# A change to a kernel

A Trainium2 kernel in raw Bass. Each change is traced through the code before it is run; then its result is given, and at the end why.

## The inputs

From the reference program:

~~~python
D_MODEL = 1024
BATCH = 1
SEQ = 256
DEPTH = 2
EPS = 1e-6
A_GROUPS = 4
A_GROUP_DIM = 128
A_CHUNK = 128
A_WIDTH = A_GROUPS * A_GROUP_DIM
B_WINDOWS = (2, 4, 8, 16)
B_GROUPS = 4
B_GROUP_DIM = 128
B_WIDTH = B_GROUPS * B_GROUP_DIM
C_HEADS = 8
C_HEAD = 64
C_WIDTH = C_HEADS * C_HEAD
C_DECAY_LORA = 64
C_AAA_LORA = 64
C_GATE_LORA = 128
C_LORA = C_DECAY_LORA + C_AAA_LORA + C_GATE_LORA
C_PROJ = 3 * C_WIDTH + C_LORA
C_GN_EPS = 64e-5
D_HEADS = 8
D_HEAD = 64
D_WIDTH = D_HEADS * D_HEAD
D_GROUPS = 2
D_STATE = 128
D_CONV = 4
D_CHUNK = 128
D_CONV_DIM = D_WIDTH + 2 * D_GROUPS * D_STATE
N_BRANCH = 4
BRANCH_WIDTH = 512
IN_SPLITS = (2 * A_WIDTH, B_WIDTH, C_PROJ, D_WIDTH, D_CONV_DIM, D_HEADS, N_BRANCH * D_MODEL)
IN_DIM = sum(IN_SPLITS)
D_FF = 3584
N_EXPERTS = 8
TOP_K = 2
N_DENSE = (DEPTH + 1) // 2
N_MOE = DEPTH // 2
kernel_name = 'hybrid_gated_4mixer_moe_trunk'
F32 = jnp.float32
~~~

The reference program's inputs, by name, type and shape:

~~~text
x: float32 [1, 256, 1024]
norm_mix_g: float32 [2, 1024]
w_in: float32 [2, 1024, 8968]
a_ln_g: float32 [2, 512]
a_ln_b: float32 [2, 512]
a_w_s: float32 [2, 4, 128, 128]
a_b_s: float32 [2, 4, 128]
b_w_pool: float32 [2, 4, 128, 128]
b_scale: float32 [2, 512]
c_mix: float32 [2, 1792]
c_w0: float32 [2, 512]
c_w2: float32 [2, 64, 512]
c_a0: float32 [2, 512]
c_a2: float32 [2, 64, 512]
c_g2: float32 [2, 128, 512]
c_k_k: float32 [2, 512]
c_k_a: float32 [2, 512]
c_r_k: float32 [2, 8, 64]
c_ln_g: float32 [2, 512]
c_ln_b: float32 [2, 512]
d_conv_w: float32 [2, 4, 1024]
d_conv_b: float32 [2, 1024]
d_dt_bias: float32 [2, 8]
d_a_log: float32 [2, 8]
d_skip: float32 [2, 8]
d_norm_g: float32 [2, 512]
w_branch: float32 [2, 4, 512, 1024]
w_out: float32 [2, 1024, 1024]
norm_ffn_g: float32 [2, 1024]
ffn_w_gate: float32 [1, 1024, 3584]
ffn_w_up: float32 [1, 1024, 3584]
ffn_w_down: float32 [1, 3584, 1024]
moe_router: float32 [1, 1024, 8]
moe_w_gate: float32 [1, 8, 1024, 3584]
moe_w_up: float32 [1, 8, 1024, 3584]
moe_w_down: float32 [1, 8, 3584, 1024]
norm_final_g: float32 [1024]
~~~

## The kernel

This version passes the check below. Parts that the changes do not touch are left out, as marked.

~~~python
from contextlib import ExitStack
import concourse.bass as bass
from concourse import mybir
F32 = mybir.dt.float32
F32R = mybir.dt.float32r
ALU = mybir.AluOpType
ACT = mybir.ActivationFunctionType
AX_X = mybir.AxisListType.X
P = 128
T = 256
D = 1024
DT = D // P
L = 2
# ... lines 14 to 17 left out
H = 8
HEADS = [0, 2, 4, 6, 1, 3, 5, 7]
S_ORDER = [0, 4, 1, 5, 2, 6, 3, 7]
CT = 14
# ... lines 22 to 28 left out
FLOOR = 1e-24
# ... lines 30 to 67 left out
CC_LIST = [("ones", T), ("eps", 1), ("gn_eps", 1), ("ident", P), ("heads", P), ("strict_up", P), ("incl_up", P), ("low2", P), ("up2", P),
           ("off", LEVELS * P), ("slots", CAP), ("slot", 1), ("count", 4 * T), ("reset", 4 * T), ("sel", H * P)]
EARLY = 16
CC, _n = {}, 0
for _name, _k in CC_LIST:
    CC[_name] = _n
    _n += _k
NCC = _n
N_KEPT = CC["count"]
# ... lines 77 to 83 left out
NREP = 3 * 512
M_USES = ([("norm1", 0), ("dt", 1), ("cb", 2), ("xt0", 3), ("xt1", 0), ("bt", 1), ("dtT", 2)]
          + [(f"row{i}", (3 + i) % 4) for i in range(4)]
          + [("st", 3), ("yd0", 0), ("yd1", 1), ("a0", 2), ("a1", 3), ("dn", 0), ("b0", 1), ("b1", 2)]
          + [("cw0", 3), ("cw1", 0), ("ca0", 1), ("ca1", 2), ("cg0", 3), ("cg1", 0), ("ss", 1),
# ... lines 89 to 102 left out
M_USES += [("mu0", 2), ("mu1", 3), ("va", 0), ("vr0", 1), ("vr1", 2)]
# ... lines 104 to 110 left out
def bank_plan(uses):
    total, plan = [0] * 4, {}
    for stage, bank in uses:
        total[bank] += 1
        assert stage not in plan
        plan[stage] = (bank, total[bank])
# ... lines 117 to 124 left out
def trunk(nc, x_in, stream, pp_in, cc_in, sw_in, rep_in, out):
    with ExitStack() as ctx:
        def sb(name, shape):
            return ctx.enter_context(nc.sbuf_tensor(name, shape, F32))
        def sem(name):
            return ctx.enter_context(nc.semaphore(name))
        x = sb("x", [P, DT, T])
        h_at = -(-nc.sbuf_base // 32) * 32
        h = sb("h", [P, DT, T])
        h_high = ctx.enter_context(nc.sbuf_tensor("h_high", [P, DT, T], F32R))
        ring_at = -(-nc.sbuf_base // 32) * 32
# ... lines 136 to 142 stand in the diff
        rstd = sb("rstd", [P, T])
        rms = sb("rms", [P, T])
        small = sb("small", [P, 256])
        arena_at = -(-nc.sbuf_base // 32) * 32
        arena = sb("arena", [P, 31336])
# ... lines 148 to 154 left out
        def tiles(at, n, w=T):
            return area(at, n * w).rearrange("p (n t) -> p n t", n=n)
        def const(name, n=P):
            return cc[:, CC[name]:CC[name] + n]
        def par(l, name, j=0, rows=P):
            return pp[0:rows, l, PP[name] + j:PP[name] + j + 1]
        def block_half(ap, v, odd):
            return ap.rearrange("p s (m two b) -> p s m two b", two=2, b=2 << v)[:, :, :, odd, :]
        def in_block(v, rows=slice(0, P)):
            at = CC["off"] + (v - 1) % LEVELS * P
            return cc[rows, at:at + 64]
        def over(ap, n):
            return ap.unsqueeze(1).to_broadcast([ap.shape[0], n, ap.shape[1]])
        def along(ap, w):
            return ap.unsqueeze(2).to_broadcast([ap.shape[0], ap.shape[1], w])
        ident, ones, heads = const("ident"), const("ones"), const("heads")
# ... lines 171 to 176 left out
        zc = tiles(4096, CT, T + 1)
# ... lines 178 to 187 left out
        ahead = small[:, 120:122]
# ... lines 189 to 215 left out
        gg = tiles(11816, 4)
        oo = tiles(6144, 4)
        kept = small[:, 128:128 + L * CT].rearrange("p (l j) -> p l j", l=L)
        w_log, c_sum, aa, kk = (tiles(20072 + i * 1024, 4) for i in range(4))
# ... lines 220 to 226 stand in the diff
        mg = [tiles(12840, 2), tiles(13352, 2), h[:, 4:6, :], h[:, 6:8, :]]
        mg_low = [part("mg_low0", 12840, [2, T]), part("mg_low1", 13352, [2, T])]
        mg_low += [nc.alloc_sbuf_tensor_at(f"mg_low{i}", [P, 2, T], F32R, offset=h_at + 4 * 512 * i) for i in (2, 3)]
        mg_high = part("mg_high", 15976, [DT, T])
# ... lines 231 to 261 left out
        tok_scale, tok_rms, slot_scale = small[:, 44:46], small[:, 46:48], small[0:CAP, 48:50]
        restart = small[:, 64:80]
        comb_tok = small[:, 82:100].rearrange("p (c e) -> p c e", c=NCH)
        place_tok = small[:, 100:118].rearrange("p (c e) -> p c e", c=NCH)
# ... lines 266 to 288 left out
        v_seq = sem("v_seq")
# ... lines 290 to 292 left out
        S = {n: sem(n) for n in (
# ... lines 294 to 296 left out
            "cum_ready e_ready kr_ready krsq ss_ready ss_sqrt rk_ready ab_ready x_ready "
            "s0_ready cent osq yc_ready gated b_done logits_top probs comb_ready xg_ready scale_ready chosen_ready htok_high_ready htok_low_ready slot_ready back_turned y_low_out rows_in rows_ready rows_turned crow_filled h_again "
           "zg_scaled gu_scaled out_ready counted htok_done flag_ready put_ready back_ready "
            "later_ready sc_later_ready by_head_ready spread_ready sr_ready vr_ready reset_ready y_high_ready y_low_ready mg_high_ready mg_low_ready y_half hg_filled weights_filled hg_high_ready hg_ready silu_tok hid_ready hid_turned eu_high_ready eu_ready y_ready zeroed back_filled back_drained h_split h_split_high gu_part").split()}
# ... lines 301 to 304 left out
        def m_free(eng, l, stage):
            bank, n = M_PLAN[stage]
            if l * M_TOTAL[bank] + n > 1:
                eng.wait_ge(m_drained[bank], l * M_TOTAL[bank] + n - 1)
# ... lines 309 to 318 left out
        def mb(stage):
            return mbank[M_PLAN[stage][0]]
# ... lines 321 to 353 left out
        class Count:
            def __init__(self, eng, own):
                self.eng, self.own, self.n = eng, own, {}
            def add(self, ins, s):
                ins.then_inc(s, 1)
                self.n[id(s)] = self.n.get(id(s), 0) + 1
            def step(self, ins, s=None):
                s = s or self.own
                self.add(ins, s)
                self.eng.wait_ge(s, self.n[id(s)])
        block = ctx.enter_context(nc.Block())
        @block.sync
        def _(sp):
            first = CC["ident"]
            sp.dma_start(cc[:, 0:first], cc_in[:, 0:first]).then_inc(consts_in, 16)
# ... lines 369 to 371 left out
            for s in range(RING):
                sp.dma_start(ring[:, s, :], stream[s]).then_inc(landed[s], 16)
                if s == 1:
                    sp.dma_start(sw[:, :], sw_in[0]).then_inc(layer_sw_in, 16)
                    sp.dma_start(cc[:, first:N_KEPT], cc_in[:, first:N_KEPT]).then_inc(all_consts_in, 16)
                    counts = cc_in[:, CC["count"]:CC["count"] + 4 * T].rearrange("p (g t) -> p g t", g=4)
                    sp.dma_start(early[:, :, :], counts[:, :, 0:EARLY]).then_inc(all_consts_in, 16)
                    sp.dma_start(rep[:, :], rep_in[0]).then_inc(layer_in, 16)
# ... lines 380 to 396 left out
        def _(pe):
            pe.wait_ge(consts_in, 16)
            def mm(o, a, b, start=True, stop=True):
                return pe.matmul(o, a, b, start=start, stop=stop, skip_group_check=True)
# ... lines 401 to 407 left out
            def fill(l, stage, last):
                last.then_inc(m_filled[M_PLAN[stage][0]], 1)
            def feature_sum(l, stage, mat, src, n, scale=1):
                m_free(pe, l, stage)
                for j in range(n):
                    last = mm(mb(stage)[:, 0:T], mat, src[:, j, :], j == 0, j == n - 1)
                fill(l, stage, last)
            def two_banks(l, name, lhs, rhs):
                for i in range(2):
                    m_free(pe, l, f"{name}{i}")
                    for j in (2 * i, 2 * i + 1):
                        last = mm(mb(f"{name}{i}")[:, (j % 2) * T:(j % 2 + 1) * T], lhs(j), rhs(j))
                    fill(l, f"{name}{i}", last)
# ... lines 421 to 430 stand in the diff
                    last = pe.transpose(mb(stage)[:, i * P:(i + 1) * P], src, ident)
                fill(l, stage, last)
            def step_rows(l):
                pe.wait_ge(layer_sw_in, 16 * (l + 1))
                m_free(pe, l, "dt")
# ... lines 436 to 439 left out
                fill(l, "dt", last)
            def project(l, lo, hi):
                for n in range(lo, hi):
# ... lines 443 to 456 left out
                    if name == "v":
# ... lines 458 to 462 left out
                        for c in range(NCH):
                            for k in range(4):
                                tc = slice(c * P, (c + 1) * P)
# ... lines 466 to 487 left out
            def mixer_d_rows(l):
                pe.wait_ge(S["conv_silu"], l + 1)
                m_free(pe, l, "cb")
# ... lines 491 to 495 left out
                fill(l, "cb", last)
# ... lines 497 to 500 left out
                m_free(pe, l, "dtT")
                for i, src in enumerate((d_dt, d_cs)):
                    for c in range(NCH):
                        last = pe.transpose(mb("dtT")[:, (2 * i + c) * H:(2 * i + c + 1) * H], src[:, c * P:(c + 1) * P],
                                            ident[0:H, 0:H])
                fill(l, "dtT", last)
                for i in range(4):
                    m_free(pe, l, f"row{i}")
                    for j in range(2):
                        hd = 2 * i + j
                        last = mm(mb(f"row{i}")[:, j * T:(j + 1) * T], ident[0:H, hd:hd + 1].to_broadcast([H, P]), d_cs)
                    fill(l, f"row{i}", last)
# ... lines 513 to 522 left out
            def mixer_d_states(l):
                m_done(pe, l, "bt")
                pe.wait_ge(S["xde_ready"], l + 1)
                m_free(pe, l, "st")
                for g in range(2):
                    last = mm(mb("st")[:, g * T:(g + 1) * T], btok[:, g, :], xde[:, g * T:(g + 1) * T])
                fill(l, "st", last)
            def mixer_d_out(l, c):
                pe.wait_ge(S["mt_ready"], 2 * (NCH * l + c + 1))
                m_free(pe, l, f"yd{c}")
# ... lines 533 to 541 left out
                fill(l, f"yd{c}", last)
# ... lines 543 to 546 left out
            def mixer_a(l):
                pe.wait_ge(S["wm_ready"], l + 1)
                for c in range(NCH):
                    pe.wait_ge(S["vn_ready"], NCH * l + c + 1)
                    m_free(pe, l, f"a{c}")
# ... lines 552 to 554 left out
                    fill(l, f"a{c}", last)
            def mixer_b(l):
                pe.wait_ge(S["pooled"], l + 1)
                two_banks(l, "b", lambda j: sw[:, SW["pool"] + j * P:SW["pool"] + (j + 1) * P], lambda j: yB[:, j, :])
            def mixer_c(l):
                def side(point):
                    merge_quarters(l, *SIDE_AT[point])
                side("cw")
# ... lines 563 to 570 stand in the diff
                pe.wait_ge(S["by_head_ready"], 1)
                head_sums(l, "ss", tmp1)
                side("bo")
                pe.wait_ge(S["rk_ready"], l + 1)
                two_banks(l, "bo", lambda j: heads, lambda j: tmp2[:, j, :])
                for c in range(NCH):
                    turn(l, f"vt{c}", [zc[:, 8 + j, 1 + c * P:1 + (c + 1) * P] for j in range(4)])
                side("sr")
                pe.wait_ge(S["spread_ready"], l + 1)
                pe.wait_ge(S["sr_ready"], l + 1)
# ... lines 581 to 585 left out
                for c in range(NCH):
                    tc = slice(c * P, (c + 1) * P)
                    half = lambda hd: slice(64 * (hd % 2), 64 * (hd % 2) + 64)
                    for q in range(2):
                        m_free(pe, l, f"n{q}{c}")
                    for i in range(4):
                        for q in range(2):
                            hd = HEADS[4 * q + i]
                            last = mm(mb(f"n{q}{c}")[:, i * P:(i + 1) * P], ar[half(hd), hd // 2, c, 0, :], nb[half(hd), hd // 2, tc])
                            if i == 3:
                                fill(l, f"n{q}{c}", last)
                    for p in range(4):
                        two = S_ORDER[2 * p:2 * p + 2]
                        for slot in two:
                            m_free(pe, l, f"s{slot}{c}")
                        for i, src in enumerate((nb, ka)):
                            for slot in two:
                                hd, st_ = HEADS[slot], f"s{slot}{c}"
                                both = ar[half(hd), hd // 2, c, :, :].rearrange("p a t -> p (a t)")
                                last = mm(mb(st_)[:, i * T:(i + 1) * T], src[half(hd), hd // 2, tc], both)
                                if i:
                                    fill(l, st_, last)
                        if p:
                            side(f"s{p}{c}")
                    for v in range(LEVELS - 1):
# ... lines 611 to 618 left out
                        m_free(pe, l, f"t{v}{c}")
# ... lines 620 to 624 left out
                        fill(l, f"t{v}{c}", last)
                        pe.wait_ge(S["later_ready"], level)
                        m_free(pe, l, f"z{v}{c}")
                        for i in range(4):
                            last = pe.transpose(mb(f"z{v}{c}")[:, i * P:(i + 1) * P], later[:, 2 * i:2 * i + 2, :].rearrange("p s b -> p (s b)"), ident)
                        fill(l, f"z{v}{c}", last)
# ... lines 631 to 633 left out
                        for g in range(2):
                            m_free(pe, l, f"x{g}{v}{c}")
                        for i in range(4):
                            for g in range(2):
                                rows = slice(64 * g, 64 * g + 64)
                                last = mm(mb(f"x{g}{v}{c}")[:, i * 64:(i + 1) * 64], zz[rows, i, :], tp[rows, i, :])
                                if i == 3:
                                    fill(l, f"x{g}{v}{c}", last)
# ... lines 642 to 723 left out
                head_sums(l, "va", tiles(7696, 4))
                side("vr")
                pe.wait_ge(S["vr_ready"], l + 1)
# ... lines 727 to 908 left out
            def gather(pair, first=False):
# ... lines 910 to 918 left out
                for i in range(0, 4, some):
                    for src in (htok_high, htok_low):
                        if first:
                            pe.wait_ge(S["htok_high_ready"], i + 2)
                            pe.wait_ge(S["htok_low_ready"], 1 if i == 0 and src is htok_high else i + 2)
# ... lines 924 to 1092 left out
        def _(act):
# ... lines 1094 to 1097 left out
            gn_eps = cc[:, CC["gn_eps"]:CC["gn_eps"] + 1]
            def drain(l, stage, ins):
                q.add(ins, m_drained[M_PLAN[stage][0]])
            def norm(x_done, stage_filled, root, sq=sq, total=mbank[0]):
                A(small[:, 63:64], eps, ACT.Sqrt).then_inc(a_seq, 1)
# ... lines 1103 to 1108 left out
            def evacuate(l, units):
                for unit in units:
                    name, i = unit
                    act.wait_ge(chunks_used, unit_chunk(l, unit) + 1)
                    src = gb(unit)[:, :]
# ... lines 1114 to 1127 left out
                    else:
                        act.wait_ge(S["kept_ready"], 1)
                        for j in range(2):
                            q.add(A(zc[:, 2 * i + j, 1:T + 1], two[:, j, :], ACT.Copy, scale=kept[:, l, 2 * i + j:2 * i + j + 1]), S["zc_kept"])
                        continue
                    q.add(ins, g_drained[G_PLAN[unit][0]])
            def mixer_d_dt(l):
                act.wait_ge(S["dt_raw"], l + 1)
                q.step(A(d_abs, d_raw, ACT.Abs))
                q.step(A(d_abs, d_abs, ACT.Exp, scale=-1.0))
                q.step(A(ahead[0:H, 0:1], par(l, "a_log", rows=H), ACT.Exp))
                q.step(A(d_ln, d_abs, ACT.Ln, bias=1.0), S["dt_exp"])
            def mixer_d(l):
# ... lines 1141 to 1145 left out
                drain(l, "bt", A(btok[:, :, :], mb("bt")[:, 0:T].rearrange("p (g n) -> p g n", g=2), ACT.Copy))
                q.step(A(small[:, 63:64], eps, ACT.Exp))
# ... lines 1148 to 1155 left out
                drain(l, "st", A(st[:, :, :], mb("st")[:, :].rearrange("p (g n) -> p g n", g=2), ACT.Copy))
# ... lines 1157 to 1163 left out
                drain(l, "dn", A(rms[:, :], mb("dn")[:, 0:T], ACT.Sqrt, scale=1.0 / 512, bias=eps))
            def mixer_a(l):
                act.wait_ge(S["v_stats"], l + 1)
                q.add(A(small[:, 16:18], small[:, 16:18], ACT.Sqrt, bias=eps), S["v_std"])
            def mixer_b(l):
                for i in range(2):
                    filled(act, l, f"b{i}")
                    for j in range(2):
                        ins = A(yB[:, 2 * i + j, :], mb(f"b{i}")[:, j * T:(j + 1) * T], ACT.Copy, scale=par(l, "b_scale", 2 * i + j))
                        (q.add(ins, a_seq) if j == 0 else drain(l, f"b{i}", ins))
            def mixer_c(l):
# ... lines 1175 to 1179 left out
                q.add(A(zc[0:64, 12, 1:T + 1], zc[0:64, 12, 1:T + 1], ACT.Tanh), S["lora_ready"])
                q.add(A(zc[:, 13, 1:T + 1], zc[:, 13, 1:T + 1], ACT.Sigmoid), S["lora_ready"])
                side("cw")
                act.wait_ge(S["kr_ready"], l + 1)
                q.add(A(tmp1[:, :, :], kk[:, :, :], ACT.Square), S["krsq"])
                for name, dst, bias in (("cw", w_log, "w0"), ("ca", aa, "a0")):
                    for i in range(2):
                        filled(act, l, f"{name}{i}")
                        for j in range(2):
                            ins = A(dst[:, 2 * i + j, :], mb(f"{name}{i}")[:, j * T:(j + 1) * T], ACT.Sigmoid,
                                    bias=par(l, bias, 2 * i + j))
                            (q.add(ins, a_seq) if j == 0 else drain(l, f"{name}{i}", ins))
                for i in range(2):
                    filled(act, l, f"cg{i}")
                    drain(l, f"cg{i}", A(gg[:, 2 * i:2 * i + 2, :], mb(f"cg{i}")[:, :].rearrange("p (j t) -> p j t", j=2), ACT.Copy))
                act.wait_ge(S["cum_ready"], l + 1)
                q.add(A(e_in[:, :, :], c_sum[:, :, :], ACT.Exp), S["e_ready"])
                q.add(A(e_neg[:, :, :], c_sum[:, :, :], ACT.Exp, scale=-1.0), S["e_ready"])
                q.add(A(e_ex[:, :, :], w_log[:, :, :], ACT.Exp), S["e_ready"])
                q.add(A(small[:, 28:32], small[:, 28:32], ACT.Exp), S["e_ready"])
# ... lines 1200 to 1206 stand in the diff
                    drain(l, f"vt{c}", A(cv[:, c, :], mb(f"vt{c}")[:, :], ACT.Copy))
                side("sr")
                z_highs(l, SIDE_AT["kt"][0] // 2 + N_SLOTS)
                for i, name in enumerate(("kt", "nt")):
                    filled(act, l, name)
                    drain(l, name, A(kbt[:, i, :], mb(name)[:, :], ACT.Copy))
                side("kt")
                for c in range(NCH):
                    side(f"s1{c}", f"s3{c}")
                    for v in range(LEVELS):
# ... lines 1217 to 1228 left out
                        for g, st_ in enumerate((f"z{v}{c}", f"y{v}{c}") if v == LEVELS - 1 else (f"z{v}{c}",)):
                            filled(act, l, st_)
                            drain(l, st_, A(zz[:, 4 * g:4 * g + 4, :], mb(st_)[:, :].rearrange("p (i t) -> p i t", i=4), ACT.Copy))
# ... lines 1232 to 1241 left out
                    for i in range(2):
                        drain(l, f"W{i}{c}", A(wb[:, i * T:(i + 1) * T], mb(f"W{i}{c}")[:, 0:T], ACT.Copy))
                    side(f"U{c}")
                    filled(act, l, f"U{c}")
                    drain(l, f"U{c}", A(ub, mb(f"U{c}")[:, :], ACT.Copy))
                    side(f"O{c}")
                    filled(act, l, f"O{c}")
                    drain(l, f"O{c}", A(oo[:, :, c * P:(c + 1) * P], mb(f"O{c}")[:, :].rearrange("p (j t) -> p j t", j=4), ACT.Copy))
                side("mu")
                act.wait_ge(S["cent"], 2 * (l + 1))
# ... lines 1252 to 1258 stand in the diff
                    n = highs[0] - 2 * l * N_LATE
                    m, b = n // 2, n % 2
                    c = chunk0(l) + NZ + m
                    act.wait_ge(landed[c % RING], 16 * (c // RING + 1))
# ... lines 1263 to 1266 left out
            def y_split(l, branch):
                for i in range(2):
                    if branch == 2:
                        act.wait_ge(S["yc_ready"], 2 * l + i + 1)
                    two = slice(2 * i, 2 * i + 2)
                    A(y_high[:, two, :], (yA, yB, yC, yD)[branch][:, two, :], ACT.Copy).then_inc(S["y_high_ready"], 1)
            def gates(l, lo, hi):
                for q4 in range(lo, hi):
# ... lines 1275 to 1286 left out
                    if (step, i) == (2, 0):
                        m_done(act, l, "b0")
                        m_done(act, l, "b1")
                        act.wait_ge(a_seq, q.n[id(a_seq)])
# ... lines 1291 to 1386 left out
            for l in range(L):
                norm(lambda i: act.wait_ge(ffn_drained, FT + i + 1) if l else act.wait_ge(x_loaded[i], 16), lambda: filled(act, l, "norm1"),
                     lambda ins: drain(l, "norm1", ins))
# ... lines 1390 to 1417 left out
                if l == 0:
                    act.dma_start(rep[:, :], rep_in[1]).then_inc(layer_in, 16)
                    act.wait_ge(chunks_used, unit_chunk(l, ("pj", 7, 0)) + 1)
                    high(1)
                if l == 0:
                    norm(lambda i: g_done(act, l, ("out", i)), lambda: filled(act, l, "norm2"), lambda ins: drain(l, "norm2", ins))
                    split_h(1)
                    dense()
                else:
# ... lines 1427 to 1434 left out
                    drain(l, "norm2", A(tok_rms, mbank[0][:, 0:2 * E:E], ACT.Sqrt, scale=1.0 / D, bias=eps))
                    act.wait_ge(S["scale_ready"], 1)
                    for i in range(2):
                        for c in range(NCH):
                            act.wait_ge(S["htok_done"], 2 * i + c + 1)
                            A(htok_high[:, c, i * 512:(i + 1) * 512], gbank[2 * i + c][:, :], ACT.Copy,
                              scale=tok_scale[:, c:c + 1]).then_inc(S["htok_high_ready"], 1)
# ... lines 1442 to 1492 left out
        def _(dve):
# ... lines 1494 to 1501 left out
            def drain(stage, ins):
                q.add(ins, m_drained[M_PLAN[stage][0]])
# ... lines 1504 to 1507 left out
            def scale(dst, bank, done):
# ... lines 1509 to 1518 left out
            def mixer_d_dt(l):
                filled(dve, l, "dt")
                drain("dt", V.tensor_scalar(d_raw, mb("dt")[0:H, 0:T], par(l, "dt_bias", rows=H), None, ALU.add))
# ... lines 1522 to 1531 left out
            def mixer_d_conv(l):
                for i in range(4):
                    g_done(dve, l, ("xbc", i))
                for k in range(4):
                    z_low(l, 8 + k)
                    for j in range(8):
# ... lines 1538 to 1540 left out
                        else:
                            ins = V.scalar_tensor_tensor(conv[:, j, :], xbc[:, j, k:k + T], w, conv[:, j, :], ALU.mult, ALU.add)
# ... lines 1543 to 1548 left out
            def mix(l, i):
                unit = ("c", i)
                dve.wait_ge(S["zc_kept"], CT * l + 2 * i + 2)
                for j in range(2):
                    z = zc[:, 2 * i + j, 2:T + 1]
                    ins = V.scalar_tensor_tensor(z, gb(unit)[:, j * T:(j + 1) * T - 1], par(l, "mix", 2 * i + j), z, ALU.mult, ALU.add)
                    q.add(ins, g_drained[G_PLAN[unit][0]] if j else v_seq)
            def mixer_d(l):
# ... lines 1557 to 1559 left out
                drain("cb", TT(cbm[:, :, :], mb("cb")[:, :].rearrange("p (i t) -> p i t", i=4), over(up, 4), ALU.mult))
                filled(dve, l, "dtT")
                drain("dtT", V.tensor_copy(area(17256, 32), mb("dtT")[:, 0:32]))
                m_done(dve, l, "dtT")
                for c in range(NCH):
                    filled(dve, l, f"xt{c}")
                    drain(f"xt{c}", TT(xd[:, c, :].rearrange("p (h d) -> p h d", h=H),
                                       mb(f"xt{c}")[:, :].rearrange("p (h d) -> p h d", h=H), along(tok[:, 0, c, :], 64), ALU.mult))
                for i in range(4):
# ... lines 1569 to 1575 left out
                    drain(f"row{i}", TT(d_end[:, 2 * i:2 * i + 2].unsqueeze(2), row[:, :, P - 1:P], tok[:, 1, 0, 2 * i:2 * i + 2].unsqueeze(2),
# ... lines 1577 to 1587 left out
                q.step(TT(xde.rearrange("p (h d) -> p h d", h=H), xd[:, 0, :].rearrange("p (h d) -> p h d", h=H), along(d_end, 64), ALU.mult),
# ... lines 1589 to 1604 left out
                for c in range(NCH):
# ... lines 1606 to 1608 left out
                    for j in range(4):
                        ins = V.scalar_tensor_tensor(yD[:, j, c * P:(c + 1) * P], conv[:, j, c * P:(c + 1) * P], par(l, "skip", j),
                                                     mb(f"yd{c}")[:, j * P:(j + 1) * P], ALU.mult, ALU.add)
                        (q.add(ins, v_seq) if j < 3 else drain(f"yd{c}", ins))
                m_done(dve, l, "yd1")
                m_done(dve, l, "yd0")
                dve.wait_ge(v_seq, q.n[id(v_seq)])
# ... lines 1616 to 1621 left out
                q.step(V.reciprocal(rstd[:, :], rms[:, :]))
                for j in range(4):
                    ins = V.scalar_tensor_tensor(yD[:, j, :], yD[:, j, :], par(l, "norm_d", j), rstd[:, :], ALU.mult, ALU.mult)
                    (q.add(ins, v_seq) if j == 0 else q.add(ins, S["yd_ready"]))
                dve.wait_ge(S["yd_ready"], q.n[id(S["yd_ready"])])
            def mixer_a(l):
# ... lines 1628 to 1631 left out
                for c in range(NCH):
                    g_done(dve, l, ("v", c))
                    q.step(V.bn_stats(small[:, 6 * c:6 * c + 6], vtok[:, c, :]))
                    q.step(V.bn_aggr(small[:, 12 + 20 * c:14 + 20 * c], small[:, 6 * c:6 * c + 6]))
                    q.step(V.tensor_copy(small[:, 16 + c:17 + c], small[:, 13 + 20 * c:14 + 20 * c]), S["v_stats"] if c else None)
                dve.wait_ge(S["v_std"], l + 1)
                q.step(V.reciprocal(small[:, 16:18], small[:, 16:18]))
                for c in range(NCH):
                    v = vtok[:, c, :]
                    q.step(V.tensor_scalar(v, v, small[:, 12 + 20 * c:13 + 20 * c], small[:, 16 + c:17 + c], ALU.subtract, ALU.mult))
                    q.step(TT(v, v, rep[:, 0:512], ALU.mult))
                    q.step(TT(v, v, rep[:, 512:1024], ALU.add), S["vn_ready"])
            def mixer_a_out(l):
                for i in range(2):
                    g_done(dve, l, ("u", i))
                for c in range(NCH):
                    filled(dve, l, f"a{c}")
                    y = yA[:, :, c * P:(c + 1) * P]
                    drain(f"a{c}", TT(y, mb(f"a{c}")[:, :].rearrange("p (g t) -> p g t", g=4),
                                      rep[:, 1024:1536].rearrange("p (g t) -> p g t", g=4), ALU.add))
                    m_done(dve, l, f"a{c}")
                    q.step(TT(y, y, u[:, :, c * P:(c + 1) * P], ALU.mult), S["ya_ready"])
            def mixer_c(l):
                def side(first, last=None):
                    products(l, SIDE_AT[first][0], SIDE_AT[last or first][1])
                z_lows(l, N_SLOTS)
                mix(l, 6)
# ... lines 1659 to 1665 stand in the diff
                r, k, v = zc[:, 0:4, 1:T + 1], zc[:, 4:8, 1:T + 1], zc[:, 8:12, 1:T + 1]
                for j in range(4):
                    ins = V.tensor_scalar(kk[:, j, :], k[:, j, :], par(l, "k_k", j), None, ALU.mult)
                    (q.add(ins, v_seq) if j < 3 else q.step(ins, S["kr_ready"]))
                dve.wait_ge(v_seq, q.n[id(v_seq)])
                z_lows(l, 6)
                side("cw")
# ... lines 1673 to 1679 left out
                mid = small[:, 20:28]
                q.step(V.tensor_scalar(mid.unsqueeze(2), by_chunk(c_sum)[:, :, P - 1:P], 0.5, None, ALU.mult))
                q.step(TT(by_chunk(c_sum), by_chunk(c_sum), along(mid, P), ALU.subtract))
                q.step(TT(small[:, 28:32], small[:, 20:28:2], small[:, 21:28:2], ALU.add))
# ... lines 1684 to 1686 left out
                m_done(dve, l, "ca1")
                for j in range(4):
                    q.add(V.tensor_scalar(k2[:, j, :], aa[:, j, :], -1.0, par(l, "k_a", j), ALU.add, ALU.mult), v_seq)
                dve.wait_ge(v_seq, q.n[id(v_seq)])
                for j in range(4):
# ... lines 1692 to 1698 stand in the diff
                    if j < 3:
                        q.add(ins, v_seq)
                    else:
                        q.step(ins, S["rk_ready"])
                dve.wait_ge(v_seq, q.n[id(v_seq)])
                side("ss", "bo")
# ... lines 1705 to 1711 stand in the diff
                    drain(f"bo{i}", TT(bv[:, 2 * i:2 * i + 2, :], mb(f"bo{i}")[:, :].rearrange("p (j t) -> p j t", j=2),
                                       v[:, 2 * i:2 * i + 2, :], ALU.mult))
                arj = ar.rearrange("p j c a t -> p (j c) a t")
                rc = r.rearrange("p j (c t) -> p j c t", c=NCH)
                q.add(TT(ar[:, :, :, 1, :], rc, e_in.rearrange("p j (c t) -> p j c t", c=NCH), ALU.mult), v_seq)
                z_lows(l, 12)
                for i in range(2):
                    filled(dve, l, f"sr{i}")
                    drain(f"sr{i}", TT(kk[:, 2 * i:2 * i + 2, :], mb(f"sr{i}")[:, :].rearrange("p (j t) -> p j t", j=2),
# ... lines 1721 to 1723 left out
                q.add(TT(arj[:, :, 0, :], by_chunk(kk), by_chunk(e_ex), ALU.mult), v_seq)
# ... lines 1725 to 1728 left out
                mask = cc[:, CC["strict_up"]:CC["strict_up"] + 2 * P]
                for c in range(NCH):
                    for g in range(2):
                        four = slice(4 * g, 4 * g + 4)
# ... lines 1733 to 1735 left out
                        drain(f"n{g}{c}", TT(xx[:, four, :], mb(f"n{g}{c}")[:, :].rearrange("p (i t) -> p i t", i=4), over(const("low2"), 4), ALU.mult))
                    for n, slot in enumerate(S_ORDER):
                        if n == 4:
                            for g in range(2):
                                four = slice(4 * g, 4 * g + 4)
                                m_done(dve, l, f"n{g}{c}")
                                q.step(TT(xx[:, four, :], xx[:, four, :], over(ident, 4), ALU.add), S["x_ready"])
                        st_ = f"s{slot}{c}"
                        filled(dve, l, st_)
                        drain(st_, TT(sc[:, slot, :, :].rearrange("p (b a) t -> p b (a t)", b=2), mb(st_)[:, :].rearrange("p (b f) -> p b f", b=2), over(mask, 2), ALU.mult))
                    z_lows(l, SIDE_AT[f"s3{c}"][1] // 2 + 2)
                    side(f"s1{c}", f"s3{c}")
                    for lv in range(LEVELS):
                        z_lows(l, SIDE_AT[f"z{lv}{c}"][1] // 2 + 3)
                        filled(dve, l, f"t{lv}{c}")
                        if lv < LEVELS - 1:
                            drain(f"t{lv}{c}", TT(tp[:, :, :], mb(f"t{lv}{c}")[:, 0:T].rearrange("p (i t) -> p i t", i=4),
                                                  over(in_block(lv), 4), ALU.mult))
                        else:
                            drain(f"t{lv}{c}", V.tensor_copy(tt[64:P, :, 0:64], mb(f"t{lv}{c}")[64:P, :].rearrange("p (i t) -> p i t", i=H)))
# ... lines 1756 to 1759 left out
                        if lv < LEVELS - 1:
                            for g in range(2):
# ... lines 1762 to 1767 left out
                                drain(f"x{g}{lv}{c}", TT(to, mb(f"x{g}{lv}{c}")[:, 0:T].rearrange("p (s m b) -> p s m b", s=4, b=2 << lv), to, ALU.add))
                        else:
# ... lines 1770 to 1772 left out
                            drain(f"x{lv}{c}", V.tensor_copy(zz[0:64, :, 64:P], mb(f"x{lv}{c}")[0:64, :].rearrange("p (i t) -> p i t", i=H)))
# ... lines 1774 to 1776 left out
                    if c == 0:
                        filled(dve, l, "S")
                        drain("S", TT(s0[:, :, :], mb("S")[:, 0:256].rearrange("p (j f) -> p j f", j=4), along(small[:, 28:32], 64), ALU.mult))
# ... lines 1780 to 1787 left out
                for i in range(2):
                    o2 = oo[:, 2 * i:2 * i + 2, :].rearrange("p j t -> p (j t)")
                    drain(f"mu{i}", V.scalar_tensor_tensor(o2, mb(f"mu{i}")[:, :], -1.0 / 64, o2, ALU.mult, ALU.add))
                    m_done(dve, l, f"mu{i}")
                    q.add(marker(), S["cent"])
# ... lines 1793 to 1799 stand in the diff
                    filled(dve, l, f"vr{i}")
                    drain(f"vr{i}", TT(oo[:, 2 * i:2 * i + 2, :], mb(f"vr{i}")[:, :].rearrange("p (j t) -> p j t", j=2),
                                       oo[:, 2 * i:2 * i + 2, :], ALU.mult))
                for i in range(2):
                    m_done(dve, l, f"vr{i}")
                for j in range(4):
                    q.add(V.tensor_scalar(oo[:, j, :], oo[:, j, :], par(l, "ln_g", j), par(l, "ln_b", j), ALU.mult, ALU.add), v_seq)
                dve.wait_ge(v_seq, q.n[id(v_seq)])
# ... lines 1808 to 1812 left out
                for i in range(2):
                    two = slice(2 * i, 2 * i + 2)
# ... lines 1815 to 1825 left out
            def y_lows(l, branch):
                for i in range(2):
                    dve.wait_ge(S["y_high_ready"], 2 * (4 * l + MERGE_ORDER.index(branch)) + i + 1)
                    two = slice(2 * i, 2 * i + 2)
# ... lines 1830 to 1997 left out
            def router():
# ... lines 1999 to 2001 left out
                q.add(V.memset(small[:, 82:118], 0.0), v_seq)
# ... lines 2003 to 2008 left out
                v1, v2, dd = small[:, 32:34], small[:, 34:36], small[:, 36:38]
                p1, p2_ = small[:, 40:42], small[:, 42:44]
                logits = mbank[1][:, 0:16].rearrange("p (c e) -> p c e", c=NCH)
                def pick(lg, top, first):
                    q.step(V.tensor_reduce(top, lg, AX_X, ALU.max))
                    q.step(TT(r3(4), lg, along(top, E), ALU.is_equal))
# ... lines 2015 to 2018 left out
                q.step(V.reciprocal(tok_scale, tok_rms), S["scale_ready"])
# ... lines 2020 to 2027 left out
                q.add(V.tensor_reduce(small[:, 80:81], mbank[1][:, 32:40], AX_X, ALU.max), v_seq)
# ... lines 2029 to 2032 left out
                dve.wait_ge(v_seq, q.n[id(v_seq)])
                q.step(V.tensor_scalar(small[:, 80:81], small[:, 80:81], CAP + 0.5, None, ALU.is_gt))
                q.step(V.tensor_copy(flag[:, 0:1], small[:, 80:81]), S["flag_ready"])
                dve.wait_ge(S["probs"], 1)
                q.add(TT(r3(4), r3(1), along(p1, E), ALU.mult), v_seq)
                q.step(TT(r3(5), r3(2), along(p2_, E), ALU.mult))
                q.step(TT(comb_tok[:, :, 0:E], r3(4), r3(5), ALU.add), S["comb_ready"])
                V.memset(back.bitcast(F32), 0.0).then_inc(S["back_ready"], 1)
            def htok_lows(i, c):
                dve.wait_ge(S["htok_high_ready"], 2 * i + c + 1)
                two = slice(i * 512, (i + 1) * 512)
                V.scalar_tensor_tensor(htok_low[:, c, two], gbank[2 * i + c][:, :], tok_scale[:, c:c + 1], htok_high[:, c, two],
                                       ALU.mult, ALU.subtract).then_inc(S["htok_low_ready"], 1)
            def again():
                own = Count(dve, S["rows_ready"])
                for c in range(NCH):
                    own.step(V.tensor_scalar(rstd[:, c * P:(c + 1) * P], ident, tok_scale[:, c:c + 1], None, ALU.mult))
# ... lines 2050 to 2058 left out
            for l in range(L):
# ... lines 2060 to 2065 left out
                for i in range(4):
                    split_h(2 * l, i)
                dve.wait_ge(chunks_used, chunk0(l) + 1)
                scale(zg[:, 0:2, :], gb(("zg", 0)), S["zg_scaled"])
                for n in range(2, 8):
# ... lines 2071 to 2080 stand in the diff
                        q.step(TT(in_block(0, rows), square("low2"), square("up2"), ALU.add))
                        q.step(TT(in_block(0, rows), in_block(0, rows), square("ident"), ALU.add))
                        for lv in range(1, LEVELS - 1):
                            q.step(TT(in_block(lv, rows), in_block(lv - 1, rows), square("off", lv - 1), ALU.add))
                    q.step(V.tensor_scalar(kept[:, :, :], pp[:, :, PP["mix"]:PP["mix"] + CT], -1.0, 1.0, ALU.mult, ALU.add), S["kept_ready"])
# ... lines 2086 to 2099 left out
            def last_norm(n):
                dve.wait_ge(m_drained[0], L * M_TOTAL[0] + 1 + n)
                q.step(V.reciprocal(rstd[:, :], rms[:, :]))
                for k in range(DT):
                    q.add(V.scalar_tensor_tensor(h[:, k, :], x[:, k, :], par(0, "norm_final", k), rstd[:, :], ALU.mult, ALU.mult), S["out_ready"])
# ... lines 2105 to 2116 left out
def kernel(x, norm_mix_g, w_in, a_ln_g, a_ln_b, a_w_s, a_b_s, b_w_pool, b_scale, c_mix, c_w0, c_w2, c_a0, c_a2, c_g2,
# ... lines 2118 to 2164 left out
    rep = np.zeros((L, P, NREP), np.float32)
# ... lines 2166 to 2186 left out
    cc = np.zeros((P, NCC), np.float32)
# ... lines 2188 to 2201 left out
~~~

## The check

Each version is built for the chip and then run in the instruction-level simulator with its race detector on. The run must end, and the outputs must be finite and agree with the reference within bounds. A version can fail by a data race, a semaphore race, a deadlock, NaN or inf, wrong values, a read of memory that it has not written, or a refusal by the build. The simulator fills memory that was never written with NaN and refuses most reads of bytes that still belong to an earlier tile.

## Change 1, to the kernel above

~~~diff
--- before.py
+++ after.py
@@ -136,7 +136,7 @@
         ring = sb("ring", [P, RING, CW])
         cc = sb("cc", [P, N_KEPT])
         early = sb("early", [P, 4, EARLY])
-        by_head = sb("by_head", [P, 4, H])
+        by_head = sb("by_head", [P, 32])
         pp = sb("pp", [P, L, NPP])
         sw = sb("sw", [P, NSW])
         rep = sb("rep", [P, NREP])
@@ -220,7 +220,7 @@
         e_in, e_neg, e_ex = (tiles(7696 + i * 1024, 4) for i in range(3))
         k2 = tiles(10792, 4)
         reset = area(8720, 1024)
-        spread = rep[0:H, 1024:1536]
+        spread = rep[:, 1024:1024 + P]
         tmp1 = tiles(18024, 4)
         tmp2 = tiles(19048, 4)
         sg = rep[:, 0:1024].rearrange("p (b f) -> p b f", b=2)
@@ -421,10 +421,16 @@
             def head_sums(l, stage, src):
                 m_free(pe, l, stage)
                 for j in range(4):
-                    last = mm(mb(stage)[0:H, 0:T], by_head[:, j, :], src[:, j, :], j == 0, j == 3)
+                    last = mm(mb(stage)[32 * j:32 * j + 32, 0:T], by_head[:, :], src[:, j, :])
                 fill(l, stage, last)
             def over_heads(l, name):
-                two_banks(l, name, lambda j: spread[:, j * P:(j + 1) * P], lambda j: rstd[0:H, :])
+                for i in range(2):
+                    m_free(pe, l, f"{name}{i}")
+                for j in (0, 2, 1, 3):
+                    rows = slice(32 * j, 32 * j + 32)
+                    last = mm(mb(f"{name}{j // 2}")[:, (j % 2) * T:(j % 2 + 1) * T], spread[rows, :], rstd[rows, :])
+                    if j % 2:
+                        fill(l, f"{name}{j // 2}", last)
             def turn(l, stage, parts):
                 m_free(pe, l, stage)
                 for i, src in enumerate(parts):
@@ -563,8 +569,17 @@
                 pe.wait_ge(S["lora_ready"], 2 * (l + 1))
                 w2 = sw[0:64, SW["w2a2"]:SW["w2a2"] + 512]
                 a2 = sw[64:P, SW["w2a2"]:SW["w2a2"] + 512]
-                two_banks(l, "cw", lambda j: w2[:, j * P:(j + 1) * P], lambda j: zc[0:64, 12, 1:T + 1])
-                two_banks(l, "ca", lambda j: a2[:, j * P:(j + 1) * P], lambda j: zc[64:P, 12, 1:T + 1])
+                for i in range(2):
+                    m_free(pe, l, f"cw{i}")
+                    m_free(pe, l, f"ca{i}")
+                    for j in range(2):
+                        tc, mc = slice(j * T, (j + 1) * T), slice((2 * i + j) * P, (2 * i + j + 1) * P)
+                        last = mm(mb(f"cw{i}")[:, tc], w2[:, mc], zc[0:64, 12, 1:T + 1])
+                        if j:
+                            fill(l, f"cw{i}", last)
+                        last = mm(mb(f"ca{i}")[:, tc], a2[:, mc], zc[64:P, 12, 1:T + 1])
+                        if j:
+                            fill(l, f"ca{i}", last)
                 two_banks(l, "cg", lambda j: sw[:, SW["g2"] + j * P:SW["g2"] + (j + 1) * P], lambda j: zc[:, 13, 1:T + 1])
                 side("ss")
                 pe.wait_ge(S["krsq"], l + 1)
@@ -1200,7 +1215,7 @@
                 side("ss")
                 filled(act, l, "ss")
                 m_done(act, l, "ss")
-                q.add(A(rstd[0:H, :], rstd[0:H, :], ACT.Sqrt), S["ss_sqrt"])
+                q.add(A(rstd[:, :], rstd[:, :], ACT.Sqrt), S["ss_sqrt"])
                 side("bo")
                 for c in range(NCH):
                     filled(act, l, f"vt{c}")
@@ -1252,7 +1267,7 @@
                 q.add(A(tiles(7696, 4)[:, :, :], oo[:, :, :], ACT.Square), S["osq"])
                 side("va")
                 filled(act, l, "va")
-                drain(l, "va", A(rstd[0:H, :], mb("va")[0:H, 0:T], ACT.Sqrt, scale=1.0 / 64, bias=gn_eps[0:H]))
+                drain(l, "va", A(rstd[:, :], mb("va")[:, 0:T], ACT.Sqrt, scale=1.0 / 64, bias=gn_eps))
                 side("vr")
             def z_highs(l, upto):
                 while highs[0] < 2 * l * N_LATE + min(upto, 2 * N_LATE):
@@ -1659,7 +1674,8 @@
                 y_lows(l, 0)
                 for c in range(NCH):
                     m_done(dve, l, f"a{c}")
-                q.step(V.tensor_copy(spread.rearrange("p (h m) -> p h m", h=H), along(ident[0:H, 0:H], 64)), S["spread_ready"])
+                q.step(V.tensor_reduce(small[:, 54:56], ident.rearrange("p (j q) -> p q j", q=32)[:, 0:2, :], AX_X, ALU.add))
+                q.step(V.tensor_copy(spread.rearrange("p (a m) -> p a m", a=2), along(small[:, 54:56], 64)), S["spread_ready"])
                 for i in range(CT // 2):
                     g_done(dve, l, ("c", i))
                 dve.wait_ge(S["pooled"], l + 1)
@@ -1692,7 +1708,7 @@
                     q.add(V.scalar_tensor_tensor(k2[:, j, :], k2[:, j, :], 1.0, k[:, j, :], ALU.add, ALU.mult), v_seq)
                 dve.wait_ge(v_seq, q.n[id(v_seq)])
                 filled(dve, l, "ss")
-                drain("ss", V.tensor_scalar(rstd[0:H, :], mb("ss")[0:H, 0:T], FLOOR, None, ALU.max))
+                drain("ss", V.tensor_scalar(rstd[:, :], mb("ss")[:, 0:T], FLOOR, None, ALU.max))
                 z_lows(l, 9)
                 for j in range(4):
                     ins = V.scalar_tensor_tensor(tmp2[:, j, :], r[:, j, :], par(l, "r_k", j), k2[:, j, :], ALU.mult, ALU.mult)
@@ -1705,7 +1721,7 @@
                 dve.wait_ge(S["e_ready"], 4 * (l + 1))
                 q.step(TT(ka[:, :, :], k2[:, :, :], e_neg[:, :, :], ALU.mult))
                 dve.wait_ge(S["ss_sqrt"], l + 1)
-                q.step(V.reciprocal(rstd[0:H, :], rstd[0:H, :]), S["sr_ready"])
+                q.step(V.reciprocal(rstd[:, :], rstd[:, :]), S["sr_ready"])
                 z_lows(l, 11)
                 for i in range(2):
                     filled(dve, l, f"bo{i}")
@@ -1793,7 +1809,7 @@
                 z_lows(l, SIDE_AT["va"][1] // 2 + 2)
                 side("mu", "va")
                 m_done(dve, l, "va")
-                q.step(V.reciprocal(rstd[0:H, :], rstd[0:H, :]), S["vr_ready"])
+                q.step(V.reciprocal(rstd[:, :], rstd[:, :]), S["vr_ready"])
                 side("vr")
                 z_lows(l, SIDE_END // 2 + 3)
                 for i in range(2):
@@ -2071,10 +2087,8 @@
                     z_low(l, n)
                 dve.wait_ge(all_consts_in, 32)
                 if l == 0:
-                    q.step(V.memset(by_head[:, :, :], 0.0))
-                    for j in range(4):
-                        ins = V.tensor_copy(by_head[:, j, 2 * j:2 * j + 2], cc[:, CC["heads"]:CC["heads"] + P:64])
-                        (q.step(ins, S["by_head_ready"]) if j == 3 else q.add(ins, v_seq))
+                    q.step(V.memset(by_head[:, :], 0.0))
+                    q.step(V.tensor_copy(by_head[:, 0:2], cc[:, CC["heads"]:CC["heads"] + P:64]), S["by_head_ready"])
                     for g in range(2):
                         rows, at = slice(64 * g, 64 * g + 64), 64 * g
                         square = lambda name, lv=0: cc[rows, CC[name] + lv * P + at:CC[name] + lv * P + at + 64]
~~~

### Trace

1. The hunks, in order.
 - `by_head` goes from `[P, 4, H]` to `[P, 32]`.
 - `spread` moves from `rep[0:H, 1024:1536]` to `rep[:, 1024:1152]`.
 - `head_sums` (stages ss, va) becomes four single matmuls, M=32, to PSUM partitions 32j to 32j+31, columns 0:T of one bank.
 - `over_heads` (sr, vr) becomes four K=32 matmuls in the order 0, 2, 1, 3 over two banks.
 - cw and ca matmuls are interleaved (banks 3, 0 and 1, 2).
 - ACT Sqrt for ss and the drain of va widen from `rstd[0:H]` to all of `rstd`.
 - `spread` is built from a `tensor_reduce` into `small[:, 54:56]`, then a copy.
 - DVE max and both reciprocals widen to 128 partitions.
 - `by_head` is filled by one memset and one copy.

2. `by_head`. `q.step(V.memset(by_head[:, :], 0.0))` waits for itself, then columns 0:2 get `heads` columns 0 and 64, signalled on `by_head_ready`. The PE waits for 1 before ss. Column 0 is the indicator of the lower 64 partitions and column 1 of the upper; columns 2 to 31 are zero. Exactly one increment occurs, as before, and all 32 columns are written before the first read. The removed copies incremented `v_seq`, but later waits use `q.n`, which counts at build time.

3. `head_sums`. j=0 writes partitions 0:32, j=1 writes 32:64, j=3 writes 96:128. Rows 32j and 32j+1 hold the sums of heads 2j and 2j+1; the other 30 rows hold zero. Does one start flag clear another's data? The zero region on trn2 is the bank by the quadrants written (the Trainium skill, PSUM page), and each j has its own quadrant, with no accumulation left. All four contract over 128 partitions, so they differ only in column tile; that page allows different column tiles into one bank. All 128 partitions are written before `mb("ss")[:, 0:T]` is read, and fill sits on the last matmul, which completes last. This place holds.

4. Could the padding rows yield inf? For ss, max(0, 1e-24) = 1e-24, root 1e-12, reciprocal 1e12: finite. For va, sqrt(0/64 + gn_eps) with gn_eps 64e-5 gives about 0.0253, reciprocal about 39.5. Those rows meet zero weights in `spread`, so they contribute 0.

5. `spread`. `ident.rearrange("p (j q) -> p q j", q=32)[:, 0:2, :]` has shape [128, 2, 4]; reducing over j gives 1 at q = p mod 32 for q in 0, 1, else 0. Partition 33 gets (0, 1); partition 64 gets (1, 0); partition 5 gets (0, 0). The copy repeats each over 64 columns. For j=1, row 32 covers output partitions 0:64 (head 2) and row 33 covers 64:128 (head 3). The values are right. The reduce is a `q.step`, so the copy waits for it. Other users of `small[:, 54:56]` would be in left-out lines; the printed ones use 44:50, 63 and 64 upward.

6. `rep` reuse. Columns 1024:1536 are read by `mixer_a_out`, and `m_done(dve, l, f"a{c}")` precedes the write for both c. The old target already occupied partitions 0:8 of these columns, and the next layer's DMA covers the entire tile either way. `spread_ready` is still awaited before sr. The PE waits for `sr_ready` or `vr_ready` before `rstd`; the widening adds partitions to the same ordered accesses.

7. cw and ca. For i=0: cw0 is bank 3, rows 0:64; ca0 is bank 1, rows 64:128. For i=1: cw1 is bank 0, ca1 is bank 2. Do two row tiles meet in a bank? No: bank 3 and bank 0 receive only rows 0:64, banks 1 and 2 only rows 64:128. Could the earlier `m_free` for ca0 deadlock? Bank 1's preceding use is b0, drained by ACT without needing cw. ca1 needs b1, likewise. Nothing circular appears, and each bank still gets one fill per stage.

8. `over_heads`, run by hand for vr (vr0 in bank 1, vr1 in bank 2).
 - j=0: operands on partitions 0:32, row tile 0, output bank 1, columns 0:256, all 128 partitions.
 - j=2: operands 64:96, row tile 64, output bank 2, columns 0:256.
 - j=1: operands 32:64, row tile 32, output bank 1, columns 256:512, fill of vr0.
 - j=3: operands 96:128, row tile 96, output bank 2, columns 256:512, fill of vr1.
 Start partitions 0, 32, 64 and 96 are legal tile positions.

9. Are j=0 and j=1 ordered in bank 1? The only waits are the two `m_free` calls before the j loop, on earlier drains; none lies between the matmuls. The Trainium skill (TensorE page) has matmuls in differing row tiles run concurrently, with starts about 4 ns apart, while keeping completion order. A 256-column stream takes over 100 ns even warm, so putting j=2 between j=0 and j=1 does not separate them. The PSUM page says different row tiles cannot access one bank at the same time, that software must synchronise them, and that disjoint columns do not help: a collision is per bank and quadrant. Both matmuls write all four quadrants of bank 1. The same holds for j=2 and j=3 in bank 2.

10. Does another line close it? The old form used `spread[:, ...]` on partitions 0:8 for every j, one row tile. The neighbouring code in `mixer_c` gives each row half its own bank: n0 takes even heads (rows 0:64), n1 odd heads (64:128); x0 and x1 are split by g; the s slots each have a bank. `over_heads` breaks that pairing. The alternation of banks reduces adjacency but orders nothing. The sr banks are in left-out lines, but sr0 carries the same pair of row tiles whatever bank it has.

11. Weighing. The arithmetic, initialisation, space and semaphore counts hold. The fault is two unordered PE writes from different row tiles into one PSUM bank, first at sr in layer 0, again at vr. The values would be right under in-order execution, so the forecast is a bank conflict reported as a data race. The remaining doubt is whether the detector sees a pair that has another bank's matmul between.

Verdict before the run: it fails with a data race (chance of passing: 27 in 100).

### Result

The version failed with a data race.

~~~text
PsumBankConflict: PSUM bank conflict (core 0): PE WRITE(m2) and the earlier PE WRITE(m2) both use PSUM bank 6, partitions 0-31, and nothing orders them: the earlier instruction is PE instruction #961 and engine PE is only synchronized with PE instructions through #904. PSUM collision: two Tensor Engine matmuls from different row tiles (stationary operands at SBUF partitions 0 and 32, tiling mode 32x128) write the same PSUM bank quadrant (partitions 0-127 and 0-127) without ordering. The PE array runs different row tiles of one tiling mode concurrently; on trn2 this is NRT error 1004 (PSUM_COLLISION) at 4 or more fp32 columns per matmul and silently wrong sums at 1-2 columns.
Prior Instruction I-1350 :  PE Matmult wait:S[m_drained3]>=7 out=[dt.float32@m2_set:[[512, 128], [1, 256]]] in=[dt.float32@rstd_set:[[256, 32], [1, 256]], dt.float32@rep_set+1024:[[1536, 32], [1, 128]]] start_tensor_calc=True stop_tensor_calc=True tile_size=(32, 128) tile_position=(0, 0) 
Current Instruction I-1352 :  PE Matmult out=[dt.float32@m2_set+256:[[512, 128], [1, 256]]] in=[dt.float32@rstd_set+8192:[[256, 32], [1, 256]], dt.float32@rep_set+50176:[[1536, 32], [1, 128]]] start_tensor_calc=True stop_tensor_calc=True tile_size=(32, 128) tile_position=(32, 0)  update:S[m_filled2]++1
~~~

## Trying a fix

Step 9 found it. In `over_heads` for sr, I-1350 is j=0 (tile_position (0, 0)) and I-1352 is j=1 ((32, 0), filling `m_filled2`). Both write m2, PSUM bank 6, unordered. Each bank must receive one row tile; 64-row halves supply that for sr and vr.

~~~diff
--- before.py
+++ after.py
@@ -221,5 +221,5 @@
         k2 = tiles(10792, 4)
         reset = area(8720, 1024)
-        spread = rep[:, 1024:1024 + P]
+        spread = rep[:, 1024:1024 + 2 * P]
         tmp1 = tiles(18024, 4)
         tmp2 = tiles(19048, 4)
@@ -428,6 +428,6 @@
                     m_free(pe, l, f"{name}{i}")
                 for j in (0, 2, 1, 3):
-                    rows = slice(32 * j, 32 * j + 32)
-                    last = mm(mb(f"{name}{j // 2}")[:, (j % 2) * T:(j % 2 + 1) * T], spread[rows, :], rstd[rows, :])
+                    rows = slice(64 * (j // 2), 64 * (j // 2) + 64)
+                    last = mm(mb(f"{name}{j // 2}")[:, (j % 2) * T:(j % 2 + 1) * T], spread[rows, (j % 2) * P:(j % 2 + 1) * P], rstd[rows, :])
                     if j % 2:
                         fill(l, f"{name}{j // 2}", last)
@@ -1675,6 +1675,7 @@
                 for c in range(NCH):
                     m_done(dve, l, f"a{c}")
-                q.step(V.tensor_reduce(small[:, 54:56], ident.rearrange("p (j q) -> p q j", q=32)[:, 0:2, :], AX_X, ALU.add))
-                q.step(V.tensor_copy(spread.rearrange("p (a m) -> p a m", a=2), along(small[:, 54:56], 64)), S["spread_ready"])
+                for b in range(2):
+                    q.step(V.tensor_reduce(rep[:, 1280 + 2 * b:1282 + 2 * b], ident.rearrange("p (j q) -> p q j", q=64)[:, 32 * b:32 * b + 2, :], AX_X, ALU.add))
+                q.step(V.tensor_copy(spread.rearrange("p (a m) -> p a m", a=4), along(rep[:, 1280:1284], 64)), S["spread_ready"])
                 for i in range(CT // 2):
                     g_done(dve, l, ("c", i))
~~~

Bank `name0` now receives only rows 0:64 and bank `name1` only rows 64:128, for sr and vr alike. Each 128-column half of `spread` selects rows 0 and 1 or 32 and 33 of its 64; the other finite rows meet zero weights. Fill counts stay unchanged. The new columns 1152:1284 of `rep` lie inside the old `spread` range, though on more partitions, so an unseen user or a later hidden fault is the remaining risk. Chance of passing: 86 in 100.

The patched version passed the check.

The run confirms that one row tile per bank ends the conflict at sr and vr and keeps the values within bounds; the patched version was not run on a chip. The patch cures the fault. It gives up the four 32-row tiles of `over_heads` for two 64-row tiles, and widens `spread` to 256 columns. "Each bank must receive one row tile" is too strong: a completion wait between the two writes would also order them.

## Why change 1 failed

The rule that decides the case stands in the message and on the PSUM page of the Trainium skill: different row tiles of one tiling mode may not write one bank and quadrant unordered, even at disjoint columns. Before the change, `spread` and `rstd[0:H, :]` kept every matmul of `over_heads` in one row tile, where queue order was enough.

On a chip the PSUM page measures error 1004 at 4 or more columns; 256 are written here, so harm is expected (this kernel on a chip: not run).

The trace in hindsight. The forecast was right. Step 9 decided it, with step 8's table of row tiles and banks. One statement in step 5 is false: that the printed users of `small` "use 44:50, 63 and 64 upward". Printed lines also use columns from 0 up to 44, among them `small[:, 16:18]`, `small[:, 20:28]`, `small[:, 28:32]` and `small[:, 40:42]`. None reaches 54:56, so its conclusion stands for the printed lines.

Step 2's meaning of the `heads` columns and step 5's remaining users rested on left-out lines. The patched version supports the first; it no longer writes `small[:, 54:56]`, so it does not test the second. The result settles step 11's doubt: the detector sees the pair despite the matmul between. The pair j=2, j=3 and the vr stage were not reached in the failing run; the patched version has neither conflict.

To carry over. When a change spreads matmul operands over more than one row tile, list row tile, tiling mode and PSUM bank for each matmul, and check that no two unordered ones from different row tiles of one tiling mode share a bank and quadrant. Disjoint columns or an interleaved matmul to another bank give no order.
